# A change to a kernel

A Trainium2 kernel in raw Bass. Each change is traced through the code before it is run; then its result is given, and at the end why.

## The inputs

From the reference program:

~~~python
D_MODEL = 1024
BATCH = 1
SEQ = 1024
DEPTH = 1
D_MIX = D_MODEL
D_SGU = D_MIX // 2
SGU_GROUPS = 4
SGU_GROUP_DIM = D_SGU // SGU_GROUPS
CHUNK = 128
N_HEADS = 8
HEAD_DIM = (D_MIX - D_SGU) // N_HEADS
N_KV_HEADS = 2
GQA_GROUP = N_HEADS // N_KV_HEADS
ROT_DIM = HEAD_DIM // 4
ROPE_THETA = 500000.0
IDX_HEADS = 8
IDX_DIM = 64
TOPK_MAX = 256
Q_BLOCK = 128
D_FF = 4 * D_MODEL
EPS = 1e-6
COL_SIZES = (D_SGU, D_SGU,
             N_HEADS * HEAD_DIM,
             N_KV_HEADS * HEAD_DIM,
             N_KV_HEADS * HEAD_DIM,
             IDX_HEADS * IDX_DIM,
             IDX_DIM,
             IDX_HEADS)
D_IN = sum(COL_SIZES)
_first_inputs = first_inputs
_narrow_inputs = first_inputs
RWKV_WIDTH = D_MODEL // 2
RWKV_HEAD = 64
RWKV_HEADS = RWKV_WIDTH // RWKV_HEAD
DECAY_LORA = 64
AAA_LORA = 64
GATE_LORA = 128
LNX_EPS = 64e-5
DECAY_SCALE = math.exp(-0.5)
SSM_WIDTH = D_MODEL // 2
SSM_GROUP = 16
SSM_GROUPS = SSM_WIDTH // SSM_GROUP
SSM_STATE = 64
def setup_inputs(seed=0):
    out = dict(first_inputs(seed))
    for name, value in second_inputs(seed + 1).items():
        if name != "x":
            out[name + "_2"] = value
    return out
def setup_inputs(seed=0):
    import zlib
    import numpy as np
    out = dict(_drawn_inputs(seed))
    spreads = {}
    factors = {}
    for name, (base, spread) in spreads.items():
        noise = np.random.default_rng([zlib.crc32(name.encode()), seed]).standard_normal(out[name].shape)
        drawn = base * np.exp(spread * noise) if base else spread * noise
        out[name] = __import__('jax').numpy.asarray(drawn.astype(out[name].dtype))
    for name, factor in factors.items():
        out[name] = (out[name] * factor).astype(out[name].dtype)
    return out
~~~

## The kernel

This version passes the check below. Parts that the changes do not touch are left out, as marked.

~~~python
from contextlib import ExitStack, nullcontext
import numpy as np
import concourse.bass as bass
from concourse import mybir
P = 128
S = 1024
D = 1024
HALF = 512
KT = D // P
NT = S // P
D_SGU = 512
HEADS = 8
HD = 64
TOPK = 256
# ... lines 15 to 61 left out
        self.sem = nc.alloc_semaphore(name) if ctx is None else ctx.enter_context(nc.semaphore(name))
# ... lines 63 to 67 left out
        self.sem, self.of, self.base, self.every = of.sem, of, base, every
    def at(self, count):
        return self.of.n + self.base + self.every * count
class Core:
    def __init__(self, nc, ctx, dram):
        self.nc, self.ctx, self.dram = nc, ctx, dram
        self.names, self.shared, self.passing = {}, {}, None
        self.ring_order, self.ring_turn = [], 0
        self.psum = ctx.enter_context(nc.psum_tensor("psum", [P, 8, HALF], F32))
# ... lines 77 to 99 left out
        self.dve_done = self.flag("dve_done")
        self.pool_done = self.flag("pool_done")
# ... lines 102 to 104 left out
    def sbuf(self, ctx, name, shape, dt=F32):
        n = self.names[name] = self.names.get(name, 0) + 1
        return ctx.enter_context(self.nc.sbuf_tensor(name if n == 1 else f"{name}_{n}", shape, dt))
# ... lines 108 to 116 left out
    def shared_flag(self, name):
        if name not in self.shared:
            self.shared[name] = Signal(self.nc, self.ctx, name)
        return self.shared[name]
# ... lines 121 to 125 left out
    def stay_busy(self, pe, bank, times):
        for _ in range(times):
            pe.matmul(self.psum[:, bank, 0:P], self.const("ident"), self.const("ident"), start=True, stop=True)
# ... lines 129 to 135 left out
    def const(self, name):
        at, n = CONST_AT[name]
        return self.consts[:, at:at + n]
class Chain:
    def __init__(self, eng, of):
        self.eng, self.of, self.n = eng, of, of.n
    def step(self, ins):
        ins.then_inc(self.of.sem, 1)
        self.n += 1
        return self.n
    def wait(self, n=None):
# ... lines 147 to 151 left out
    sem, value = chain
# ... lines 153 to 169 left out
def rms_norm(nc, K, ctx, src, tiles, out, gain, bias=None, add=None, size=None, eps="eps",
             side=None, store=None):
# ... lines 172 to 277 left out
def opening(nc, K, x, of, cos, sin, room, w_val):
    LATER = 2 * KT
    FIRST_BY_PE, ALTERNATE = KT + 1, 3
    psum = K.psum
    with ExitStack() as ctx:
# ... lines 283 to 285 left out
        part, row, sq = room[:, 0, :], room[0:1, 1, :], room[:, 2:4, :]
# ... lines 287 to 297 left out
        _, after = K.turn_of_ring()
# ... lines 299 to 308 left out
        with nc.Block(no_gpsimd_drain=True) as block:
# ... lines 310 to 368 left out
            def _(dve):
                c = Chain(dve, K.dve_done)
                def add_slab(i):
# ... lines 372 to 377 left out
                    else:
                        dve.wait_ge(slab_added.sem, i)
                        ins = dve.scalar_tensor_tensor(out=to, in0=w, scalar=silu_c[:, k:k + 1], in1=to,
# ... lines 381 to 387 left out
                c(dve.tensor_scalar(turns[:, P:2 * P], K.const("rope_swap"), 1.0, None, op0=ALU.mult, op1=ALU.add,
                                    accum_out=other_sign[:]))
# ... lines 390 to 419 left out
            def _(act):
# ... lines 421 to 438 left out
                act.wait_ge(K.dve_done.sem, at["angle"])
                act.activation(cos[:], sin[:], ACT.Abs).then_inc(K.act_done.sem, 1)
                act.wait_ge(K.act_done.sem, act0 + 2)
                act.activation(cos[:], cos[:], ACT.Sin, scale=-1.0, bias=quarter[:]).then_inc(K.act_done.sem, 1)
                act.activation(sin[:], sin[:], ACT.Sin).then_inc(K.act_done.sem, 1)
# ... lines 444 to 455 left out
SCORED = [7, 6, 5, 4, 3, 2]
SIGNED = 2
HALF_ULP = 2.0 ** -24 * (1 + 2.0 ** -20)
def score_at(b):
    return P * (b * (b + 1) // 2)
# ... lines 461 to 473 left out
def rotate_and_score(nc, K, x, parts, rot, cos, sin, packed, partner, score, val, w_idx, w_val, bits):
# ... lines 475 to 477 left out
    psum = K.psum
    used0, loaded0 = K.slab_used.n + RING, [f.n for f in K.slab_loaded]
    ahead, after = K.turn_of_ring()
# ... lines 481 to 485 left out
    with ExitStack() as ctx:
# ... lines 487 to 514 left out
        with nc.Block(no_gpsimd_drain=True) as block:
# ... lines 516 to 547 left out
            def _(pe):
# ... lines 549 to 562 left out
                pe.wait_ge(K.shared_flag("w_val_landed").sem, K.shared_flag("w_val_landed").n)
# ... lines 564 to 591 left out
            def _(act):
# ... lines 593 to 609 left out
                for t in range(N):
# ... lines 611 to 616 left out
                    act.activation(rot[:, t, :], two(2 * (t % 2)), ACT.Copy).then_inc(K.acc_free.sem, 1)
# ... lines 618 to 620 left out
            def _(pool):
# ... lines 622 to 629 left out
                def unpack(g):
                    pool.wait_ge(rotated, g + 1)
                    for n, t in enumerate(GROUPS[g]):
                        for h in range(2):
                            at = 2 * TURN * n + h * TURN
                            pool.dma_start(rot[h * HD:h * HD + TURN, t, :], packed[at:at + TURN, :]).then_inc(unpacked.sem, 16)
# ... lines 636 to 648 left out
                pool.memset(score[:, 0:score_at(2)], 0.0).then_inc(causal_done, 1)
# ... lines 650 to 654 left out
                pool.wait_ge(causal_done, 3 + len(SCORED))
            @block.vector
            def _(dve):
# ... lines 658 to 661 left out
                def rotate(g):
# ... lines 663 to 665 left out
                    dve.stream_shuffle(other[rows], packed[rows, :], PARTNER).then_inc(swapped, 1)
                    dve.wait_ge(swapped, g + 1)
                    dve.tensor_tensor(out=packed[rows, :], in0=packed[rows, :], in1=cos[rows, :], op=ALU.mult).then_inc(times_cos, 1)
                    dve.tensor_tensor(out=other[rows], in0=other[rows], in1=sin[rows, :], op=ALU.mult).then_inc(times_sin, 1)
                    dve.wait_ge(times_cos, g + 1)
                    dve.wait_ge(times_sin, g + 1)
                    dve.tensor_tensor(out=packed[rows, :], in0=packed[rows, :], in1=other[rows], op=ALU.subtract).then_inc(rotated, 1)
# ... lines 673 to 677 left out
                def add_mod(q):
# ... lines 679 to 689 left out
                    else:
                        dve.wait_ge(mod_added.sem, mod_added.n + q)
                        ins = dve.scalar_tensor_tensor(out=to, in0=slab, scalar=weight, in1=to, op0=ALU.mult,
                                                       op1=ALU.add)
                    ins.then_inc(mod_added.sem, 1)
                def add_head(i):
# ... lines 696 to 703 left out
                    else:
                        dve.wait_ge(score_added, i)
                        ins = dve.scalar_tensor_tensor(out=to, in0=relu(i), scalar=w, in1=to, op0=ALU.mult, op1=ALU.add)
# ... lines 707 to 736 left out
    K.tile_split.n += KT
    for t in range(N):
# ... lines 739 to 746 stand in the diff
    NARROW, FOLDS = TILES - 1, 3
    UNFOLDED = (0, 10, 11, 12, 13, 14, 15, 20, 21, 22, 26, 29)
    folded = [i for i in range(31) if i not in UNFOLDED]
    LEFT = (SCORED[NARROW] + 1) * P >> (FOLDS - 1)
    ours, theirs = slice(SIGNED, TILES), slice(0, SIGNED)
    slabs = 2 * RING
    ahead, after = K.turn_of_ring()
    assert ahead
    with ExitStack() as ctx:
# ... lines 756 to 762 left out
        power = K.sbuf(ctx, "minus_half", [P, 1])
        above = K.sbuf(ctx, "above", [P, 2, S], mybir.dt.uint8)
# ... lines 765 to 771 stand in the diff
        bias = K.sbuf(ctx, "b_spatial", [P, 4, P])
        ms = K.sbuf(ctx, "mean_squares", [P, NT, 4])
        marks = K.sbuf(ctx, "marks", [P, (SCORED[NARROW] + 1) * P])[:]
        partner = K.sbuf(ctx, "rot_partners", [P, S])
        mixed = [rot[:, 2 + m // 2, m % 2 * HALF:(m % 2 + 1) * HALF] for m in range(4)] * 2
        mixed[6:8] = [merged[:, 4, m * HALF:(m + 1) * HALF] for m in range(2)]
        gated_squares = [rot[:, o, :] for o in GATED_SQUARES]
        gated_squared = K.sq_ready
        scrap = mixed[0]
        used0, loaded0, load0 = K.slab_used.n, [f.n for f in K.slab_loaded], K.load_done.n
        pool0, pe0 = K.pool_done.n, K.pe_done.n
        mod_made = K.shared_flag("mod_added")
        (slab_rounded, slab_split, token_ready, token_gelued, gate_gelued, squared, mean_made, power_set, inverted, normed, mask_made,
         mix_ready, mix_biased, test_made, signs_counted, narrow_folded, rows_packed, rotated) = (K.flag(n).sem for n in (
# ... lines 786 to 791 left out
        with nc.Block(no_gpsimd_drain=True) as block:
            @block.sync
            def _(sp):
                sp.dma_start(w[:], K.dram["w_spatial"]).then_inc(K.load_done.sem, 16)
                sp.dma_start(bias[:], K.dram["b_spatial"].broadcast_to([P, 4, P])).then_inc(K.load_done.sem, 16)
                sp.wait_ge(K.shared_flag("rot_unpacked").sem, K.shared_flag("rot_unpacked").n)
                for n, t in enumerate(LAST_ROTATED):
                    for h in range(2):
                        at, of = (2 * n + h) * TURN, h * HD
                        sp.dma_start(packed[at:at + TURN, :], rot[of:of + TURN, t, :]).then_inc(rows_packed, 16)
# ... lines 802 to 810 left out
                for n, t in enumerate(LAST_ROTATED):
                    for h in range(2):
                        at = (2 * n + h) * TURN
                        sp.dma_start(rot[h * HD:h * HD + TURN, t, :], packed[at:at + TURN, :]).then_inc(unpacked.sem, 16)
            @block.tensor
            def _(pe):
# ... lines 817 to 855 left out
                def mix(g):
# ... lines 857 to 860 left out
                    for h in range(2):
                        for q in range(4):
# ... lines 863 to 868 stand in the diff
                for n in range(4):
                    for k in range(4):
# ... lines 871 to 882 left out
                mix(0)
                gate(2)
# ... lines 885 to 899 stand in the diff
                    act.wait_ge(K.slab_used.sem, used0 + RING + RING + t + 1)
                    act.wait_ge(K.pe_done.sem, pe0 + 1)
                    act.activation(zu[:, t, :], K.psum[:, 2 * t:2 * t + 2, :].rearrange("p b f -> p (b f)"),
                                   ACT.Gelu_apprx_tanh).then_inc(gate_gelued, 1)
                def square(n):
# ... lines 905 to 907 left out
                    for g in range(4):
                        ins = act.activation(scrap[:, g * P:(g + 1) * P], zv[:, n, g * P:(g + 1) * P], ACT.Square,
                                             accum_out=ms[:, n, g:g + 1])
# ... lines 911 to 924 left out
                def count_signs(i):
                    act.wait_ge(test_made, i + 1)
                    for j in range(SIGNED):
                        b = SCORED[j]
                        if i:
                            act.wait_ge(signs_counted, SIGNED * (i - 1) + j + 1)
# ... lines 931 to 942 stand in the diff
                        gelu(n)
                    if i in SQUARES:
                        square(SQUARES[i])
                    if i in ROUNDED:
# ... lines 947 to 955 stand in the diff
                    b, before = SCORED[NARROW], FOLDS * folded.index(i)
                    pool.wait_ge(test_made, i + 1)
                    pool.tensor_scalar(marks, score[:, score_at(b):score_at(b + 1)], test[:, NARROW:NARROW + 1].bitcast(F32),
                                       None, op0=ALU.is_ge).then_inc(narrow_folded, 1)
# ... lines 960 to 988 left out
                def rotate_last(part):
                    rows, other = packed[turned_rows, :], partner[turned_rows, :]
                    if part == 0:
                        pool.wait_ge(rows_packed, 6 * 16 * len(LAST_ROTATED))
                        ins = pool.tensor_tensor(out=rows, in0=rows, in1=cos[turned_rows, :], op=ALU.mult)
                    elif part == 1:
                        ins = pool.tensor_tensor(out=other, in0=other, in1=sin[turned_rows, :], op=ALU.mult)
                    else:
                        pool.wait_ge(rotated, 2)
                        ins = pool.tensor_tensor(out=rows, in0=rows, in1=other, op=ALU.subtract)
                    ins.then_inc(rotated, 1)
                def gated(m):
                    g, h = m // 2, m % 2
                    pool.wait_ge(mix_biased, m + 1)
                    pool.tensor_tensor(out=zu[:, g, h * HALF:(h + 1) * HALF], in0=mixed[m],
                                       in1=zu[:, g, h * HALF:(h + 1) * HALF], op=ALU.mult).then_inc(K.pool_done.sem, 1)
# ... lines 1005 to 1009 left out
                for i in range(31):
                    if i in folded:
                        fold_narrow(i)
                    else:
                        pool.wait_ge(test_made, i + 1)
# ... lines 1015 to 1022 left out
                    for n in SCALED.get(i, ()):
                        scale(n)
                    for t in REST.get(i, ()):
# ... lines 1026 to 1032 stand in the diff
            def _(dve):
                c = Chain(dve, K.dve_done)
                def add_bias(m):
                    g = m // 2
                    dve.wait_ge(mix_ready, m + 1)
                    if m in (4, 5):
                        dve.wait_ge(K.pool_done.sem, pool0 + m - 3)
                    dve.scalar_tensor_tensor(
# ... lines 1041 to 1043 left out
                        .then_inc(mix_biased, 1)
# ... lines 1045 to 1048 left out
                def count_above(j, limit, op=ALU.is_ge):
                    if counted[j % 2]:
                        c.wait(counted[j % 2])
                    counted[j % 2] = c.step(dve.tensor_scalar(
                        above[:, j % 2, 0:(SCORED[j] + 1) * P], keys(j), limit, None, op0=op, op1=ALU.add,
                        accum_out=count[:, j:j + 1]))
                    return counted[j % 2]
# ... lines 1056 to 1059 left out
                def count_folded(i):
                    dve.wait_ge(narrow_folded, FOLDS * (folded.index(i) + 1))
                    c.wait(counted[NARROW % 2])
                    counted[NARROW % 2] = c.step(dve.tensor_scalar(
                        above[:, NARROW % 2, 0:LEFT], marks[:, 0:LEFT], 1.0, None, op0=ALU.mult, op1=ALU.add,
                        accum_out=count[:, NARROW:NARROW + 1]))
# ... lines 1066 to 1075 left out
                def add_mod_bias():
# ... lines 1077 to 1081 left out
                    for first, gain in ((16, "g_post_mix"), (40, "g_post_ffn")):
                        ins = dve.tensor_tensor(out=K.mod[:, first:first + 8], in0=K.mod[:, first:first + 8],
# ... lines 1084 to 1106 left out
                c.wait(next_test(theirs, 30, tested))
                dve.sem_inc(test_made, 1)
                for i in range(31):
# ... lines 1110 to 1116 left out
                    taken = c.step(dve.scalar_tensor_tensor(out=take[:, ours], in0=count[:, ours], scalar=TOPK - 0.5,
                                                            in1=below[:, ours], op0=ALU.is_ge, op1=ALU.not_equal))
                    dve.wait_ge(signs_counted, SIGNED * (i + 1))
                    theirs_taken = c.step(dve.tensor_tensor(out=take[:, theirs], in0=count[:, theirs], in1=most[:],
                                                            op=ALU.is_le))
                    added = add_bit(ours, bit, taken)
                    theirs_added = add_bit(theirs, bit, theirs_taken)
                    if bit:
                        tested = next_test(ours, bit - 1, added)
                        next_test(theirs, bit - 1, theirs_added)
# ... lines 1127 to 1142 stand in the diff
    K.load_done.n += 32
    unpacked.n += 32 * len(LAST_ROTATED)
    K.pool_done.n += 6
    K.pe_done.n += 1
    K.sq_ready.n += len(GATED_SQUARES)
    mod_made.n += 1
# ... lines 1149 to 1155 stand in the diff
    steps = [(b, u) for b in order for u in range(HEADS)]
    pairs = len(steps) // 2
    EVICT, DIVIDE, SQUARE, MEAN, SCALE, STORE = 18, 19, 19, 20, 21, 23
    BY_TOKEN, TURN_Y, VALUES_FROM = 9, 11, 5
    banks = [(i, half) for i, (b, _) in enumerate(steps) for half in range(1 if b < 4 else 2)]
    bank_of = {step: n for n, step in enumerate(banks)}
    last_bank = [max(n for n, (of, _) in enumerate(banks) if of == i) for i in range(len(steps))]
# ... lines 1163 to 1170 left out
    with ExitStack() as ctx:
        logit = rot[:, 0:COPIES, :]
        above = K.sbuf(ctx, "above", [P, S], mybir.dt.uint8)
        equal, rank = K.sbuf(ctx, "equal", [P, S]), K.sbuf(ctx, "rank", [P, S])
        count, need = K.sbuf(ctx, "count", [P, 1]), K.sbuf(ctx, "ties_needed", [P, 1])
# ... lines 1176 to 1179 left out
        y = K.sbuf(ctx, "y_by_token", [P, 2, HEADS, HD])
        scrap = K.sbuf(ctx, "square_out", [P, HEADS * HD])
# ... lines 1182 to 1188 left out
             "y_turned", "y_stored", "power_set", "gated_gain_taken"))
        psum = K.psum
# ... lines 1191 to 1196 stand in the diff
                return psum[:, bank, 0:n]
            return psum[:, bank:bank + 2, :].rearrange("p b f -> p (b f)")[:, 0:n]
        def wait_copied(eng, n):
            eng.wait_ge(p_copied[copier(n)], copied_by[n])
        def turned_bank(n):
# ... lines 1202 to 1204 left out
            return (turned[:, (i // HEADS) % 2, k:k + width, u % 2, u // 2, :],
                    psum[:, TURNED + n % 2, 0:width * P].rearrange("p (k t) -> p k t", t=P))
        def copies_of(i, who):
# ... lines 1208 to 1216 stand in the diff
            if steps[i][0] < 4:
                return [LOGITS + i % 4]
# ... lines 1219 to 1223 left out
        def wait_turned(eng, n):
            i = banks[n][0]
            eng.wait_ge(p_turned, n + 1)
            if i >= 2 * HEADS:
                eng.wait_ge(pv_ready, i // HEADS - 1)
        with nc.Block(no_gpsimd_drain=True) as block:
            @block.gpsimd
            def _(pool):
                for h in range(2):
                    half = gated[:, 3, h * HALF:(h + 1) * HALF]
                    pool.tensor_tensor(out=half, in0=out[:, 0, h * HALF:(h + 1) * HALF], in1=half, op=ALU.mult) \
                        .then_inc(K.pool_done.sem, 1)
# ... lines 1236 to 1243 stand in the diff
                wait_ties(pool, 1)
                for t in range(4):
                    pool.wait_ge(gain_taken, t + 1)
                    pool.tensor_tensor(out=gated[:, t, :], in0=gated[:, t, :], in1=gated_root, op=ALU.mult) \
                        .then_inc(gated_normed.sem, 1)
# ... lines 1249 to 1254 left out
            def _(pe):
# ... lines 1256 to 1297 left out
                def by_token(a):
                    pe.wait_ge(y_evicted, a + 1)
                    for j in range(4):
                        mm = pe.transpose(psum[:, VALUES + a % 2, j * P:(j + 1) * P], y_t[:, a % 2, j * P:(j + 1) * P],
                                          K.const("ident"))
                    mm.then_inc(y_by_token, 1)
                def turn_y(a):
                    pe.wait_ge(y_scaled, a + 1)
                    flat = y[:, a % 2].rearrange("p h d -> p (h d)")
                    for j in range(4):
# ... lines 1308 to 1319 stand in the diff
                    if p < pairs:
                        logits(p)
                    if p < 4:
                        K.stay_busy(pe, LOGITS + 1, 3)
                    if 1 <= p <= pairs:
                        turn(2 * p - 2)
                    if p == VALUES_FROM:
                        pe.wait_ge(gated_rooted.sem, gated_rooted.n + 1)
                    if VALUES_FROM <= p <= pairs:
                        values((p - VALUES_FROM) // 4, (p - VALUES_FROM) % 4)
                    if p == pairs + 1:
                        for part in range(4):
# ... lines 1332 to 1339 stand in the diff
                        turn_y(a)
            @block.scalar
            def _(act):
                def exponentials(i):
                    b, u = steps[i]
                    a, n = i // HEADS, (b + 1) * P
# ... lines 1346 to 1348 left out
                    act.activation(logit[:, i % COPIES, 0:n], logit[:, i % COPIES, 0:n], ACT.Exp, scale=-1.0,
                                   bias=low[:, a % 2, u:u + 1], accum_out=total[:, a % SUMS, u:u + 1]) \
# ... lines 1351 to 1354 left out
                def mean_square(a):
# ... lines 1356 to 1358 left out
                    act.activation(scrap[:], y[:, a % 2].rearrange("p h d -> p (h d)"), ACT.Square,
                                   accum_out=ms[:, a % 2:a % 2 + 1]).then_inc(y_squared, 1)
                def log_gated():
                    act.wait_ge(gated_summed.sem, gated_summed.n + 1)
                    act.activation(gated_root, psum[:, GATED_SUM:GATED_SUM + 2, :].rearrange("p b f -> p (b f)"), ACT.Ln,
                                   scale=1.0 / D_SGU, bias=K.col("eps")).then_inc(gated_rooted.sem, 1)
                def root_gated():
                    act.wait_ge(gated_rooted.sem, gated_rooted.n + 1)
                    act.activation(gated_root, gated_root, ACT.Exp, scale=-0.5).then_inc(gated_rooted.sem, 1)
# ... lines 1368 to 1376 stand in the diff
                        root_gated()
                    for n in copies_of(i - 1, 0):
# ... lines 1379 to 1381 left out
                    for a in due(i, EVICT, HEADS):
                        evict(a)
                    for a in due(i, SQUARE, HEADS):
                        mean_square(a)
            @block.vector
            def _(dve):
# ... lines 1388 to 1393 stand in the diff
                    if part == 0:
                        c(dve.tensor_scalar(above[:, 0:n], s, found_j, None, op0=ALU.is_gt, op1=ALU.add,
                                            accum_out=count[:]))
                    if part == 1:
                        c(dve.tensor_scalar(same, s, found_j, AWAY, op0=ALU.not_equal, op1=ALU.mult))
                    if part == 2:
                        c(dve.tensor_scalar(need[:], count[:], -AWAY, AWAY * TOPK, op0=ALU.mult, op1=ALU.add))
                        c(dve.tensor_tensor_scan(at, away[:].broadcast_to([P, n]), same, 0.0, ALU.add, ALU.subtract))
                    if part == 3:
                        c(dve.scalar_tensor_tensor(out=same, in0=at, scalar=need[:], in1=same, op0=ALU.subtract,
                                                   op1=ALU.min))
# ... lines 1405 to 1411 stand in the diff
                    if u == 0 and b in SCORED:
                        c.wait(selected[a - 1])
                    dve.wait_ge(logits_ready, i + 1)
                    if i >= COPIES:
                        dve.wait_ge(p_turned, last_bank[i - COPIES] + 1)
                    dve.tensor_tensor_reduce(out=logit[:, i % COPIES, 0:n], in0=keys(logit_banks(i)[0], n),
                                             in1=never[:, score_at(b):score_at(b + 1)], scale=-HD ** -0.5,
                                             scalar=3.0e38, op0=ALU.add, op1=ALU.min,
                                             accum_out=low[:, a % 2, u:u + 1]).then_inc(logits_masked, 1)
                def divide(a):
                    dve.wait_ge(exp_done, HEADS * (a + 1))
# ... lines 1423 to 1430 left out
                def mean(a):
                    m = ms[:, a % 2:a % 2 + 1]
                    dve.wait_ge(y_squared, a + 1)
                    dve.tensor_scalar(m, m, 1.0 / (HEADS * HD), EPS, op0=ALU.mult, op1=ALU.add).then_inc(mean_made, 1)
# ... lines 1435 to 1439 left out
                def store(a):
                    b = order[a]
                    dve.wait_ge(y_turned, a + 1)
                    dve.tensor_tensor(out=out[:, :, b * P:(b + 1) * P],
# ... lines 1444 to 1450 stand in the diff
                    if i % 2:
                        for n in copies_of(i - 2, 1):
                            to, of = turned_bank(n)
                            wait_turned(dve, n)
                            dve.tensor_copy(to, of).then_inc(copied_by_dve, 1)
                    if i // HEADS < len(SCORED):
                        select(i // HEADS, i % HEADS)
                    for a in due(i, DIVIDE, HEADS):
                        divide(a)
                    for a in due(i, MEAN, HEADS):
                        mean(a)
                    for a in due(i, SCALE, HEADS):
                        scale(a)
# ... lines 1464 to 1470 stand in the diff
    SLOTS, REC = 6, 7 * HALF
    x_kept, p1_kept_dram, hid_dram, s2_dram = kept
    ahead, after = K.turn_of_ring()
    assert ahead
    halves = (slice(0, HALF), slice(HALF, S))
    (x, x_operand), (room, room_operand), (hid_b, hid_operand) = x_twin, room_twin, hid_twin
    psum = K.psum
    ones = K.const("ones")
# ... lines 1479 to 1518 left out
    with ExitStack() as ctx:
        pairs, pairs_operand = K.twin(ctx, "h_half", [P, 2 * KT * HALF])
        parts, parts_operand = K.twin(ctx, "weight_parts", [P, 4 * KT * P])
# ... lines 1522 to 1647 left out
        with nc.Block(no_gpsimd_drain=True) if shared_block is None else nullcontext(shared_block) as block:
# ... lines 1649 to 1810 left out
            def _(pe):
# ... lines 1812 to 1869 left out
                def sum_squares(bank, group, begins=True, idle=0):
                    many = SQUARES[group][1]
                    for i in range(many):
                        j = begin[group] + i
                        K.stay_busy(pe, 4, idle)
                        wait(pe, sq_made, j + 1)
                        sum_of(bank, sq_at(j), begins=begins and i == 0, ends=i == many - 1).then_inc(sq_summed.sem, 1)
# ... lines 1877 to 1893 left out
                def up(what, i):
                    side, slot, of, bank = {
# ... lines 1896 to 2334 left out
            def _(dve):
# ... lines 2336 to 2352 left out
                def step(ins):
                    made[0] += 1
                    ins.then_inc(tmp_made.sem, 1)
# ... lines 2356 to 2405 left out
                def rest_of_first_h(k):
# ... lines 2407 to 2409 left out
                    if bias is None:
                        ins = dve.tensor_tensor(out=low, in0=of, in1=high, op=ALU.subtract)
                    else:
                        ins = dve.scalar_tensor_tensor(out=low, in0=of, scalar=bias(k), in1=high, op0=ALU.add, op1=ALU.subtract)
# ... lines 2414 to 2418 left out
                def make_term(of, a, b, sign=None):
                    if sign is None:
                        ins = dve.tensor_tensor(out=wide(of[2]), in0=a, in1=b, op=ALU.subtract)
                    else:
                        ins = dve.scalar_tensor_tensor(out=wide(of[2]), in0=a, scalar=-1.0, in1=b, op0=ALU.mult, op1=ALU.subtract)
# ... lines 2424 to 2749 left out
ALPHA, RHO, BETA, KAPPA, BETA_END, KAPPA_END, V_PART, N_PARTS = 0, 1, 2, 3, 4, 5, 6, 7
SHIFT_ORDER = (13, 12) + tuple(first + j for j in range(WT) for first in (0, 4, 8))
def shift_and_features(nc, K, h, parts, parts_dram, decay_dram, gate_dram, mag, s5_dram, w_ahead, block):
# ... lines 2753 to 2756 left out
    psum = K.psum
# ... lines 2758 to 2762 left out
    ahead, after = K.turn_of_ring()
# ... lines 2764 to 2783 left out
    with ExitStack() as ctx:
# ... lines 2785 to 2796 left out
        dt, are, small, em, theta, turns, cos, sin, half, t0, t1, nr, ar, ai, rden, cr, ci = (
# ... lines 2798 to 2886 left out
                    done(("before", j, g), dve.tensor_tensor(out=tmp[:, g, :], in0=run[:, g, :], in1=rate[:, g, :],
                                                             op=ALU.subtract))
# ... lines 2889 to 3347 left out
                    act.wait_ge(dve_sem, dve_at["before", j, g])
# ... lines 3349 to 3426 left out
def rwkv_chunks(nc, K, parts_dram, con, decay, y, bonus, gate, room, more_room, u_tokens, u_dram, block, w_parts):
    H, LEVELS = HEADS, 4
    TURNS = 4
    with ExitStack() as ctx:
# ... lines 3431 to 3450 left out
        parts = room.rearrange("p a s -> p (a s)")[:, 0:2 * N_PARTS * W2] \
# ... lines 3452 to 3474 left out
        psum = K.psum
# ... lines 3476 to 3500 left out
        with nullcontext():
# ... lines 3502 to 3518 left out
            def _(pe):
# ... lines 3520 to 3616 left out
                def grow(n, lv):
# ... lines 3618 to 3875 left out
            def _(dve):
# ... lines 3877 to 3940 left out
                def make_rho(n):
                    dve.wait_ge(maps_ready, n + 1)
                    for c in range(2):
                        ins = dve.tensor_tensor(out=rho[:, c], in0=bank_heads(4 + c, P)[:, :, 0:CH],
                                                in1=parts[:, n % 2, RHO, :, chunk(c)], op=ALU.add)
                    ins.then_inc(rho_made, 1)
                def make_y(n):
                    dve.wait_ge(inside_copied, 2 * n + 2)
                    dve.wait_ge(y_ready, n + 1)
                    for c in range(2):
                        at = y[:, :, n * P + c * CH:n * P + (c + 1) * CH]
                        ins = dve.tensor_tensor(out=at, in0=bank_heads(5)[:, c * WT:(c + 1) * WT, :], in1=at, op=ALU.add)
                    ins.then_inc(y_made, 1)
                def scale_y(n):
                    dve.wait_ge(rooted, n + 1)
                    dve.wait_ge(squared, n + 1)
                    for j in range(WT):
                        at = y[:, j, tokens(n)]
                        ins = dve.scalar_tensor_tensor(out=at, in0=at, scalar=K.col("lnx_w", j),
# ... lines 3960 to 4024 left out
            def _(pool):
# ... lines 4026 to 4041 left out
                def decays(n):
                    if n:
                        pool.wait_ge(m_made, n)
                    for c in range(2):
                        ins = pool.tensor_tensor(
# ... lines 4047 to 4075 left out
    ahead, after = K.turn_of_ring()
# ... lines 4077 to 4153 left out
def rwkv_output(nc, K, out, y, parts, w_parts, g_a, gate_dram, s5, s5_dram, u_dram, last_tile, block):
# ... lines 4155 to 4158 left out
    psum = K.psum
    used0, loaded0 = K.slab_used.n + RING, [f.n for f in K.slab_loaded]
    high0, split0, tile0, xhigh0 = K.slab_high.n, K.slab_split.n, K.tile_split.n, K.tile_high.n
    free0, gated0, load0, pool0 = K.acc_free.n + 2, K.posted.n + 2, K.load_done.n, K.pool_done.n
    ahead, after = K.turn_of_ring()
# ... lines 4164 to 4299 left out
def ssm_blocks(nc, K, s5, u, y, block):
    mag, table, q, win_t, toeplitz = s5
    N, B, QUADS = SSM_TILES, BLOCK, SSM_TILES // 4
    psum = K.psum
    with ExitStack() as ctx:
# ... lines 4305 to 4317 left out
        with nullcontext():
# ... lines 4319 to 4359 left out
            def _(pe):
# ... lines 4361 to 4369 left out
                def state_inputs(four):
                    pe.wait_ge(u_copied, 2 * four + 2)
                    if four >= 2:
                        pe.wait_ge(K.dve_done.sem, at["turned", four - 2])
# ... lines 4374 to 4391 left out
                def add_states(four):
                    if four == 0:
                        pe.wait_ge(q_landed.sem, q_landed.n + 16)
                    for o in range(2):
                        pe.wait_ge(K.dve_done.sem, at["states", four, o])
# ... lines 4397 to 4462 left out
def combine(nc, K, ya, yb, ys, gate, gate_dram, last_four, block):
# ... lines 4464 to 4470 left out
    psum = K.psum
    weights = [K.dram["w_glu"][n // 2 + KT * (n % 2)] for n in range(N)]
    ahead, after = K.turn_of_ring()
# ... lines 4474 to 4478 left out
    with ExitStack() as ctx:
# ... lines 4480 to 4483 left out
        gated, mixed, half_ready, half_passed = (K.flag(n).sem for n in (
# ... lines 4485 to 4488 left out
        with nullcontext():
# ... lines 4490 to 4569 left out
            def _(dve):
# ... lines 4571 to 4576 left out
                def gate_value(t):
                    dve.wait_ge(landed[t // 2].sem, landed0[t // 2] + 16)
                    dve.wait_ge(K.acc_free.sem, accfree0 + 2 * t + 1)
                    dve.tensor_tensor(out=yb[:, t, :], in0=yb[:, t, :], in1=gate[:, t, :], op=ALU.mult).then_inc(gated, 1)
                def mix(t, cols, count):
                    dve.wait_ge(gated, t + 1)
# ... lines 4583 to 4609 left out
def build(nc, dram):
    with ExitStack() as ctx:
        K = Core(nc, ctx, dram)
        full, narrow = KT * P, WT * P
        K.ring_order = [
            (dram["w_ada"], full), ([dram["w_rot"][t] for t in ROT_ORDER], full), (dram["w_v"], full),
            (dram["w_out"], full), ([dram["w_shift"][t] for t in SHIFT_ORDER], full), (dram["w_u2"], full),
            (dram["w_rwkv_proj"], narrow), ([dram["w_glu"][n // 2 + KT * (n % 2)] for n in range(2 * KT)], narrow),
            (dram["w_out2"], full),
        ]
        K.passing = []
        x_t = dram["x"].rearrange("(t p) s -> p t s", p=P)
        merged, merged_operand = K.twin(ctx, "merged", [P, KT, S])
        with ExitStack() as proj:
            rot = K.sbuf(proj, "q_k_qi_ki", [P, 10, S])
            val = K.sbuf(proj, "values", [P, NT, P])
            w_idx = K.sbuf(proj, "w_idx", [P, NT, HEADS])
# ... lines 4627 to 4632 stand in the diff
                    parts = K.pair(inner, "h", [P, KT, S])
# ... lines 4634 to 4641 stand in the diff
            ("x_kept", (P, KT, S)), ("first_products", (FT // 2, P, HALF)), ("hidden_terms", (FT // 2, P, 7 * HALF)),
            ("weight_sums", (FT // 2, P, HALF)))] for n in range(2)]
        mag = K.sbuf(ctx, "magnitude", [P, SSM_TILES])
        shared = ExitStack()
        block = shared.enter_context(nc.Block(no_gpsimd_drain=True))
        with ExitStack() as mid:
            x2 = K.twin(mid, "x2", [P, KT, S])
            o, o_operand = K.twin(mid, "o", [P, FT // 2, HALF])
            w_ahead = mix_and_ffn(nc, K, x2, (merged, merged_operand), (o, o_operand), dram["w_out"], x_t, dram["w_ff1"], dram["w_ff2"], lambda t: K.mod[:, 32 + t:33 + t],
# ... lines 4651 to 4659 left out
            parts = x2[1][:], o_operand[:].rearrange("p (t a) f -> p t (a f)", a=2)
# ... lines 4661 to 4805 left out
    name, shape = _OUT
# ... lines 4807 to 4810 left out
~~~

## The check

Each version is built for the chip and then run in the instruction-level simulator with its race detector on. The run must end, and the outputs must be finite and agree with the reference within bounds. A version can fail by a data race, a semaphore race, a deadlock, NaN or inf, wrong values, a read of memory that it has not written, or a refusal by the build. The simulator fills memory that was never written with NaN and refuses most reads of bytes that still belong to an earlier tile. The race detector takes semaphore waits and drains, with what follows from them, as order. Queue order serves between TensorE's matmuls and transposes, except in the row-tile case below; on another engine it does not order a compute instruction's write after an earlier compute instruction's read, whatever the distance. It also counts as data races, when nothing orders them, two engines on one PSUM bank and 32-partition quadrant, reads included; two matmuls from different row tiles of one tiling mode into one bank and quadrant; and two Pool instructions in which different Q7 cores both read or both write the same 16 partitions, the cores being counted from each operand's start partition. A wait on an engine's compute instruction covers its earlier compute instructions. Most reads of SBUF or PSUM bytes last written under another tensor's name are refused, padding included.

## Change 1, to the kernel above

~~~diff
--- before.py
+++ after.py
@@ -739,8 +739,8 @@
         K.slab_loaded[t % RING].n += 16
     for q in range(FIRST_BY_RING, LATER):
         K.slab_loaded[2 + q % 2].n += 16
-GATED_SQUARES, GATED_SUM = (0, 1, 4), 0
-def select_and_gate(nc, K, parts, merged, score, bits, rot, found, cos, sin, packed):
+GATED_SQUARES, GATED_SUM = (0, 1), 0
+def select_and_gate(nc, K, parts, merged, score, bits, rot, found, side, cos, sin, packed):
     high, low = parts
     zu = merged[:, 0:4, :]
     TILES = len(SCORED)
@@ -765,7 +765,7 @@
         signs = K.sbuf(ctx, "signs", [P, SIGNED, S], mybir.dt.bfloat16)
         count = K.sbuf(ctx, "count", [P, TILES])
         below = K.sbuf(ctx, "below_zero", [P, TILES])
-        most, side, grow = (K.sbuf(ctx, n, [P, SIGNED]) for n in ("most_less", "side", "to_next"))
+        most = K.sbuf(ctx, "most_less", [P, SIGNED])
         take, sign, test, top = (ints(n, [P, TILES]) for n in ("bit_taken", "sign_bits", "test_bits", "top_bit"))
         step = ints("step_bits", [P, 31, TILES])
         w = K.sbuf(ctx, "w_spatial", [P, 4, P])
@@ -863,6 +863,13 @@
                             mm = pe.matmul(K.psum[:, 2 * g + h, q * P:(q + 1) * P], zv[:, h * 4 + q, g * P:(g + 1) * P],
                                            w[:, g, :], start=True, stop=True)
                         mm.then_inc(mix_ready, 1)
+                def sum_squares(t):
+                    if t == 0:
+                        pe.wait_ge(mix_biased, 2)
+                    pe.wait_ge(gated_squared.sem, gated_squared.n + t + 1)
+                    for h in range(2):
+                        pe.matmul(K.psum[:, GATED_SUM + h, :], K.const("ones"), gated_squares[t][:, h * HALF:(h + 1) * HALF],
+                                  start=(t == 0), stop=False)
                 for n in range(4):
                     for k in range(4, KT):
                         tokens(n, k, 4, 3)
@@ -885,15 +892,11 @@
                 mix(1)
                 gate(3)
                 mix(2)
-                pe.wait_ge(mix_biased, 1)
-                K.stay_busy(pe, 0, 20)
+                sum_squares(0)
+                pe.wait_ge(mix_biased, 3)
+                K.stay_busy(pe, 2, 6)
                 mix(3)
-                pe.wait_ge(mix_biased, 4)
-                for t, squares in enumerate(gated_squares):
-                    pe.wait_ge(gated_squared.sem, gated_squared.n + t + 1)
-                    for h in range(2):
-                        pe.matmul(K.psum[:, GATED_SUM + h, :], K.const("ones"), squares[:, h * HALF:(h + 1) * HALF],
-                                  start=(t == 0), stop=False)
+                sum_squares(1)
             @block.scalar
             def _(act):
                 def gelu_gate(t):
@@ -931,12 +934,16 @@
                         act.activation(signs[:, j, 0:(b + 1) * P], score[:, score_at(b):score_at(b + 1)], ACT.Sign,
                                        scale=side[:, j:j + 1], bias=test[:, j:j + 1].bitcast(F32),
                                        accum_out=count[:, j:j + 1]).then_inc(signs_counted, 1)
+                def square_gated(t):
+                    act.wait_ge(K.pool_done.sem, pool0 + 2 * t + 2)
+                    act.activation(gated_squares[t], zu[:, t, :], ACT.Square).then_inc(gated_squared.sem, 1)
                 round_slab(0)
                 round_slab(1)
                 act.activation(scrap[:, 0:1], K.col("eps"), ACT.Gelu_apprx_tanh)
                 GELUS = {2: (0,), 3: (1,), 5: (2, 3), 10: (4,), 11: (5,), 15: (6, 7)}
                 SQUARES = {4: 0, 6: 1, 7: 2, 8: 3, 12: 4, 16: 5, 17: 6, 18: 7}
                 ROUNDED, GATES = {13: 0, 14: 1, 20: 2, 21: 3}, {19: 0, 22: 1, 25: 2, 29: 3}
+                GATED_SQUARED = {28: 0, 30: 1}
                 for i in range(31):
                     count_signs(i)
                     for n in GELUS.get(i, ()):
@@ -947,9 +954,8 @@
                         round_half(ROUNDED[i])
                     if i in GATES:
                         gelu_gate(GATES[i])
-                for t, squares in enumerate(gated_squares):
-                    act.wait_ge(K.pool_done.sem, pool0 + 2 * t + 2)
-                    act.activation(squares, zu[:, t, :], ACT.Square).then_inc(gated_squared.sem, 1)
+                    if i in GATED_SQUARED:
+                        square_gated(GATED_SQUARED[i])
             @block.gpsimd
             def _(pool):
                 def fold_narrow(i):
@@ -1026,7 +1032,6 @@
                         rest_of_half(t)
                     for m in GATED.get(i, ()):
                         gated(m)
-                pool.wait_ge(test_made, 32)
                 gated(4)
                 gated(5)
             @block.vector
@@ -1127,16 +1132,7 @@
                         c.wait()
                         dve.sem_inc(test_made, 1)
                 c.wait()
-                c(dve.tensor_tensor(out=found[:, theirs], in0=found[:, theirs], in1=top[:, theirs], op=ALU.bitwise_or))
-                dve.sem_inc(test_made, 1)
-                for j in range(SIGNED):
-                    count_above(j, found[:, j:j + 1].bitcast(F32), ALU.is_gt)
-                c(dve.scalar_tensor_tensor(out=grow[:], in0=found[:, theirs].bitcast(F32), scalar=-HALF_ULP, in1=side[:],
-                                           op0=ALU.mult, op1=ALU.mult))
-                c(dve.scalar_tensor_tensor(out=grow[:], in0=count[:, theirs], scalar=TOPK - 0.5, in1=grow[:],
-                                           op0=ALU.is_ge, op1=ALU.mult))
-                c(dve.tensor_tensor(out=found[:, theirs].bitcast(F32), in0=found[:, theirs].bitcast(F32), in1=grow[:],
-                                    op=ALU.add))
+                c.step(dve.tensor_tensor(out=found[:, theirs], in0=found[:, theirs], in1=top[:, theirs], op=ALU.bitwise_or))
                 K.dve_done.n = c.n
                 add_bias(6)
                 add_bias(7)
@@ -1149,7 +1145,7 @@
     K.slab_used.n += slabs
     for f in K.slab_loaded:
         f.n += 32
-def attend(nc, K, rot, val, never, found, out, gated):
+def attend(nc, K, rot, val, never, found, side, out, gated):
     LOGITS, TURNED, VALUES = 4, 2, 0
     COPIES, SUMS = 4, 4
     order = [1] + SCORED + [0]
@@ -1191,6 +1187,7 @@
         p_copied = (copied_by_act, copied_by_dve)
         gated_squares = turned[:, 1].rearrange("p k g j t -> p (k g j t)")[:, 0:S]
         gated_root = rot[:, COPIES, :]
+        squares_of = {2: gated_root, 3: gated_squares}
         gated_squared, gated_summed, gated_rooted, gated_normed = K.sq_ready, K.sq_used, K.root_ready, K.scaled
         def keys(bank, n):
             if n <= HALF:
@@ -1208,9 +1205,11 @@
             if not 0 <= i < len(steps):
                 return []
             return [n for n in range(bank_of[(i, 0)], last_bank[i] + 1) if copier(n) == who]
-        tie_steps, before_ties = 6, K.dve_done.n + 1
-        def wait_ties(eng, a):
-            eng.wait_ge(K.dve_done.sem, before_ties + tie_steps * (a + 1))
+        tie_steps, settle_steps, before_ties = 6, 4, K.dve_done.n + 1
+        def ties_of(j):
+            return before_ties + tie_steps * (j + 1) + settle_steps * min(j + 1, SIGNED)
+        def wait_ties(eng, j):
+            eng.wait_ge(K.dve_done.sem, ties_of(j))
         def logit_banks(i):
             if i < HEADS:
                 return [LOGITS + 2 * (i % 2)]
@@ -1236,8 +1235,8 @@
                 pool.memset(power[:], -0.5).then_inc(power_set, 1)
                 wait_ties(pool, 0)
                 for t in range(4):
-                    if t == 3:
-                        pool.wait_ge(gated_squared.sem, gated_squared.n + 1)
+                    if t in squares_of:
+                        pool.wait_ge(gated_squared.sem, gated_squared.n + t - 1)
                     pool.tensor_scalar(gated[:, t, :], gated[:, t, :], K.col("g_out_sgu", t), None, op0=ALU.mult) \
                         .then_inc(gain_taken, 1)
                 pool.wait_ge(gated_rooted.sem, gated_rooted.n + 2)
@@ -1308,12 +1307,13 @@
                         mm = pe.transpose(psum[:, VALUES + a % 2, j * P:(j + 1) * P], flat[:, j * P:(j + 1) * P],
                                           K.const("ident"))
                     mm.then_inc(y_turned, 1)
-                def sum_gated():
-                    pe.wait_ge(gated_squared.sem, gated_squared.n + 1)
+                def sum_gated(t):
+                    pe.wait_ge(gated_squared.sem, gated_squared.n + t - 1)
                     for h in range(2):
-                        mm = pe.matmul(psum[:, GATED_SUM + h, :], K.const("ones"), gated_squares[:, h * HALF:(h + 1) * HALF],
-                                       start=False, stop=True)
-                    mm.then_inc(gated_summed.sem, 1)
+                        mm = pe.matmul(psum[:, GATED_SUM + h, :], K.const("ones"),
+                                       squares_of[t][:, h * HALF:(h + 1) * HALF], start=False, stop=(t == 3))
+                    if t == 3:
+                        mm.then_inc(gated_summed.sem, 1)
                 for name in ("rot_unpacked", "rot_last_unpacked"):
                     pe.wait_ge(K.shared_flag(name).sem, K.shared_flag(name).n)
                 for p in range(pairs + 5):
@@ -1332,8 +1332,8 @@
                             values(NT - 1, part)
                     if 1 <= p <= pairs:
                         turn(2 * p - 1)
-                    if p == 2:
-                        sum_gated()
+                    if p in (1, 2):
+                        sum_gated(p + 1)
                     for a in due(p, BY_TOKEN, 4):
                         by_token(a)
                     for a in due(p, TURN_Y, 4):
@@ -1368,9 +1368,10 @@
                 for i in range(len(steps) + 8):
                     if i < len(steps):
                         exponentials(i)
-                    if i == 3:
-                        act.wait_ge(K.pool_done.sem, K.pool_done.n + 2)
-                        act.activation(gated_squares, gated[:, 3, :], ACT.Square).then_inc(gated_squared.sem, 1)
+                    if i in (1, 3):
+                        act.wait_ge(K.pool_done.sem, K.pool_done.n + i - 1)
+                        act.activation(squares_of[2 + i // 2], gated[:, 2 + i // 2, :], ACT.Square) \
+                            .then_inc(gated_squared.sem, 1)
                     if i == 5:
                         log_gated()
                     if i == 9:
@@ -1388,6 +1389,15 @@
                 c = Chain(dve, K.dve_done)
                 selected = []
                 c(dve.memset(away[:], AWAY))
+                def settle(j):
+                    n, found_j = (SCORED[j] + 1) * P, found[:, j:j + 1].bitcast(F32)
+                    c(dve.tensor_scalar(above[:, 0:n], never[:, score_at(SCORED[j]):score_at(SCORED[j] + 1)], found_j, None,
+                                        op0=ALU.is_gt, op1=ALU.add, accum_out=count[:]))
+                    c(dve.scalar_tensor_tensor(out=need[:], in0=found_j, scalar=-HALF_ULP, in1=side[:, j:j + 1],
+                                               op0=ALU.mult, op1=ALU.mult))
+                    c(dve.scalar_tensor_tensor(out=need[:], in0=count[:], scalar=TOPK - 0.5, in1=need[:],
+                                               op0=ALU.is_ge, op1=ALU.mult))
+                    c(dve.tensor_tensor(out=found_j, in0=found_j, in1=need[:], op=ALU.add))
                 def select(j, part):
                     s, n = never[:, score_at(SCORED[j]):score_at(SCORED[j] + 1)], (SCORED[j] + 1) * P
                     found_j, same, at = found[:, j:j + 1].bitcast(F32), equal[:, 0:n], rank[:, 0:n]
@@ -1405,7 +1415,7 @@
                     if part == 4:
                         c(dve.scalar_tensor_tensor(out=s, in0=s, scalar=found_j, in1=same, op0=ALU.is_le, op1=ALU.mult))
                         selected.append(c.n)
-                        assert c.n == before_ties + tie_steps * (j + 1)
+                        assert c.n == ties_of(j)
                 def mask(i):
                     b, u = steps[i]
                     a, n = i // HEADS, (b + 1) * P
@@ -1444,7 +1454,12 @@
                                       in0=psum[:, VALUES + a % 2, :].rearrange("p (j t) -> p j t", t=P),
                                       in1=K.col("g_out_attn", 0, 4).unsqueeze(2).broadcast_to([P, 4, P]),
                                       op=ALU.mult).then_inc(y_stored, 1)
+                last_rows_back = K.shared_flag("rot_last_unpacked")
+                dve.wait_ge(last_rows_back.sem, last_rows_back.n)
+                settle(0)
                 for i in range(len(steps) + 10):
+                    if i == HEADS - 3:
+                        settle(1)
                     if i < len(steps) and i % 2 == 0:
                         mask(i)
                         mask(i + 1)
@@ -1464,7 +1479,7 @@
                     for a in due(i, STORE, HEADS):
                         store(a)
                 K.dve_done.n = c.n
-        for f, n in ((gated_squared, 1), (gated_summed, 1), (gated_rooted, 2), (gated_normed, 4), (K.pool_done, 2)):
+        for f, n in ((gated_squared, 2), (gated_summed, 1), (gated_rooted, 2), (gated_normed, 4), (K.pool_done, 2)):
             f.n += n
 def mix_and_ffn(nc, K, x_twin, room_twin, hid_twin, weights, x_from, w_up, w_down, gain, bias, first, x_dram, kept, out=None, shared_block=None):
     OUTS, MIX, PAIRS, STEPS = 4, 2 * KT, FT // 2, 56
@@ -4627,6 +4642,7 @@
             score = K.sbuf(proj, "score", [P, score_at(NT)])
             bits = K.sbuf(proj, "bit_table", [P, 2, 31], I32)
             found = K.sbuf(proj, "found_bits", [P, len(SCORED)], I32)
+            side = K.sbuf(proj, "side", [P, SIGNED])
             with ExitStack() as angles:
                 cos, sin, packed = (K.sbuf(angles, name, [P, S]) for name in ("cos", "sin", "rot_rows"))
                 with ExitStack() as inner:
@@ -4634,8 +4650,8 @@
                     w_val = score[:, 0:KT * 136].rearrange("p (k f) -> p k f", k=KT)
                     opening(nc, K, merged, x_t, cos, sin, rot, w_val)
                     rotate_and_score(nc, K, merged, parts, rot, cos, sin, packed, score[:, 0:S], score, val, w_idx, w_val, bits)
-                select_and_gate(nc, K, parts, merged, score, bits, rot, found, cos, sin, packed)
-            attend(nc, K, rot, val, score, found, merged[:, 4:8, :], merged[:, 0:4, :])
+                select_and_gate(nc, K, parts, merged, score, bits, rot, found, side, cos, sin, packed)
+            attend(nc, K, rot, val, score, found, side, merged[:, 4:8, :], merged[:, 0:4, :])
         K.clear_passing()
         x3 = nc.dram_tensor("x3", (P, KT, S), F32).ap()
         kept = [[nc.dram_tensor(f"{name}_{n}", shape, F32).ap() for name, shape in (
~~~

### Trace

1. The hunks, in order.
 - `GATED_SQUARES` drops from `(0, 1, 4)` to `(0, 1)`, and `select_and_gate` gains the parameter `side`.
 - `side` and `grow` leave its allocations; `most` stays.
 - PE gets `sum_squares(t)` on banks 0 and 1. `sum_squares(0)` goes before `mix(3)`, and busy work moves from bank 0 to bank 2 (6 times). `sum_squares(1)` comes last.
 - ACT squares at i=28 and i=30 instead of after its loop.
 - Pool loses `wait_ge(test_made, 32)` before `gated(4)`.
 - DVE keeps only the OR into `found`, as `c.step`. The tie settlement moves to `attend` as `settle(j)`, 4 steps each.
 - `attend` takes `side`, squares tile 2 into `gated_root` and tile 3 into `gated_squares`, changes `ties_of`, and makes DVE wait on `rot_last_unpacked`. Sq_ready there grows by 2.
 - `side` is allocated in `proj`.

2. PE, banks 0 and 1. Do the sums start while bank 0 or 1 is still being read? `add_bias(m)` waits `mix_ready` m+1, and `mix(g)` writes bank 2g+h, so banks 0 and 1 belong to m=0 and 1. `pe.wait_ge(mix_biased, 2)` covers both reads. Bank 2 belongs to m=2, and `pe.wait_ge(mix_biased, 3)` precedes the busy matmuls there. `mix(3)` writes banks 6 and 7.

3. The accumulation. The t=0 matmuls carry `start=True`; t=1, 2 and 3 carry `start=False`. A second start in bank 0 or 1 in between would clear the written bits, as the Trainium skill's PSUM page says. Between them stand busy work on bank 2, `mix(3)` on 6 and 7, then in `attend` busy work on bank 5, turns on banks from 2, and logits from 4. `values` on bank 0 begins at p=5, behind `gated_rooted.n + 1`. The group is whole: tiles 0, 1, 2, 3.

4. Deadlock in `select_and_gate`? ACT at i=28 waits `pool0 + 2`, that is `gated(0)` and `gated(1)`; these need `mix_biased` 2, from `mix(0)`, which PE issues before `gate(2)`. `gate(3)` and `mix(2)` are issued before `sum_squares(0)`, so `gelu_gate(3)` at ACT i=29 does not need the sum. PE then waits for the i=28 square, and `mix(3)` follows. ACT at i=30 waits `pool0 + 4`, `gated(3)`, whose mix is `mix(1)`, also earlier; `count_signs(30)` has already been issued. The remaining link is where DVE calls `add_bias(0)` and `add_bias(1)`, and where `GATED` puts the first products. Those lines are left out. If they came after DVE's `wait_ge(signs_counted, 60)` at i=29, ACT would hang at i=28; nothing printed shows that.

5. Is `rot[:, 0]` or `rot[:, 1]` in use at i=28? `mixed` takes rot 2 and 3, `scrap` is rot 2. `zv` has eight 512-wide rows; its definition is left out. `mixed[6:8]` lands in `merged[:, 4]` only after `mix(3)`. The SP transfers touch `LAST_ROTATED` tiles, not listed; `attend` uses rot 0 to 4 as scratch, so live rotated tiles must lie higher. No printed access collides.

6. Pool's removed wait. What did it order? `gated(4)` waits `mix_biased` 5, reads `mixed[4]`, and writes `zu[:, 2]`. The bias result is ordered by that wait. The ACT gelu into `zu[:, 2]` was read out of banks 4 and 5 before `mix(2)` could refill them; the waits inside `mix` are left out and unchanged. No operand is shared with DVE's selection tail. `test_made` now peaks at 1+30=31, and the largest surviving wait is 31, at i=30. That closes the count.

7. The last `found` update is only `c.step`. Can `settle(0)` read it early? `K.dve_done.n = c.n` includes it. `attend` builds a new Chain and runs `c(dve.memset(away[:], AWAY))`; the calling form is left out, but `select` relies on it to wait after each step, and a wait to that count needs the OR's increment too. `found` is therefore finished.

8. Counts in `attend`. With base B=`K.dve_done.n`, the memset gives B+1=`before_ties`. `settle(0)` adds 4. `select(0, ·)` adds 1+1+2+1+1=6 over i=0..4, total before+10; `ties_of(0)`=before+6+4. `settle(1)` runs at i=5, then select 1 ends at i=12 with before+20; `ties_of(1)`=before+12+8. Select 2: before+26=18+8. Select 5: before+44=36+8. The assert holds.

9. Data of `settle`. `above`, `count` and `need` are free at i=5, since select 0 finished at i=4. Column 1 of `found` is first needed at i=8. `never` for tile j is masked in place only in part 4 of its own select, so the count sees raw scores. The formula is the former one by column: found × -HALF_ULP × side, kept if count ≥ 255.5. The operands are SBUF columns on DVE, all legal.

10. New early writes. `above` and the others are allocated where cos, sin and packed stood, and an outgoing SP transfer may still read `packed`. Formerly DVE reached these buffers only behind `logits_ready`, thus behind PE's wait. Now `dve.wait_ge(last_rows_back.sem, last_rows_back.n)` precedes `settle(0)`; its total has grown by `32 * len(LAST_ROTATED)`, all 16-unit completions. The `away` memset was before any such wait already.

11. `side` across scopes. It is allocated in `proj` before `angles`, so it stays live and under one name during `attend`. Its writer is in left-out DVE lines, before `count_signs` uses it. Growth is 8 bytes before padding; no total can be formed.

12. Squares in `attend`. ACT at i=1 waits `K.pool_done.n + 0`, which after `+= 6` means `gated(5)` is complete, and writes `gated_root` (rot 4). At i=3 it waits +2. PE `sum_gated(2)` at p=1 waits n+1, `sum_gated(3)` at p=2 waits n+2; Pool's gain writes for t=2 and 3 wait the same values. `log_gated` overwrites `gated_root` after `gated_summed`, incremented by the last t=3 matmul; the TensorE page of the Trainium skill states matmuls complete in program order, so t=2's read is over.

13. A hang there? ACT i=1 needs mask 1, whose logits came at p=0; the square is issued before the copies. PE p=1 issues logits for 2 and 3 and both turns before `sum_gated(2)`. ACT i=3 needs mask 3, from p=1. No cycle forms.

14. Old squares in rot 0 and 1: the PE reads carry no increment, but DVE's mask writes wait `logits_ready` from a later PE instruction, which covers them.

15. Weighing. No printed line yields a fault. The riskiest new access is `settle(0)` writing over the old `packed` bytes, closed by the `last_rows_back` wait. The residual risks are the unseen placement of the first biases against ACT's i=28 wait, and unseen uses of rot 0 and 1. The forecast is a pass.

Verdict before the run: it passes the check (chance of passing: 80 in 100).

### Result

The version failed with a data race.

~~~text
RaceCondition: Single-core race (core 0)
WRITE(q_k_qi_ki) without proper synchronization with prior op READ(q_k_qi_ki) which is Pool instruction #209, but this WRITE is only synchronized with Pool instructions through #208.
Prior Instruction I-2651 :  PL TensorTensor wait:S[mix_biased]>=5 out=[dt.float32@merged_set+2048:[[8192, 128], [1, 512]]] in=[dt.float32@q_k_qi_ki_set+2048:[[10240, 128], [1, 512]], dt.float32@merged_set+2048:[[8192, 128], [1, 512]]] op=AluOpType.mult  update:S[pool_done]++1
Current Instruction I-4637 : DVE TENSOR_TENSOR_REDUCE_ADD_MIN wait:S[logits_ready]>=3 out=[dt.float32@q_k_qi_ki_set+2048:[[10240, 128], [1, 256]], dt.float32@minus_max_set+2:[[16, 128], [1, 1]]] in=[dt.float32@psum_set+2048:[[4096, 128], [1, 256]], dt.float32@score_set+128:[[4608, 128], [1, 256]], 300000000000000000000000000000000000000, -0.125] isa_opcode=174 verify=True op_name=TENSOR_TENSOR_REDUCE_ADD_MIN rd1_en=True subdim=0 shape=CustomDveShape.TTSS imm2=0.0 row=1 perf_max=0 stateful=False 
~~~

## Why change 1 failed

Another version passed the same check. Against the failing version:

~~~diff
--- before.py
+++ after.py
@@ -1422,6 +1422,8 @@
                     if u == 0 and b in SCORED:
                         c.wait(selected[a - 1])
                     dve.wait_ge(logits_ready, i + 1)
+                    if i == 2:
+                        dve.wait_ge(K.pool_done.sem, K.pool_done.n)
                     if i >= COPIES:
                         dve.wait_ge(p_turned, last_bank[i - COPIES] + 1)
                     dve.tensor_tensor_reduce(out=logit[:, i % COPIES, 0:n], in0=keys(logit_banks(i)[0], n),
~~~

The message names a Pool read and a DVE write. The read is `gated(4)`: `in0=mixed[m]`, and `mixed[4]` is the first half of tile 2 of `rot`, element offset 2048. The write is `mask(2)` into `logit[:, i % COPIES, 0:n]`, offset 2048, 256 columns, after `logits_ready` 3.

In the passing kernel the third entry of `GATED_SQUARES` made ACT wait for `pool0 + 6`. PE then waited for that square before it reached `attend`, so every `logits_ready` implied that `gated(4)` and `gated(5)` had finished. With two entries the highest such wait is `pool0 + 4`, which ends at `gated(3)`. The new ACT wait at i=1 does ask for six, but PE meets its result in `sum_gated(2)`, after `logits(1)`, which yields `logits_ready` 3. No wait printed on DVE's path supplies the edge.

The repair's `dve.wait_ge(K.pool_done.sem, K.pool_done.n)` at i=2 asks for all six products, so it cures the race. The rule, that a cross-engine write after a read needs a semaphore path, comes from the message and from the Trainium skill's "Trainium Architecture — The Big Picture", which calls unsynchronized access a real hazard. On a chip a late Pool could multiply logits instead of the biased mix. How often is not run.

The trace in hindsight. Step 5 recorded that `mixed` takes rot 2 and 3, but asked only about rot 0 and 1 at i=28 and closed with "No printed access collides." Step 14 again checked only rot 0 and 1 against DVE's mask writes. It was assumed that `logits_ready` still covered everything done in the previous block.

Step 6 looked at what the deleted `test_made` wait ordered, and never listed the other removed edge: ACT's `pool0 + 2 * t + 2` at t=2, with PE's wait for the third square. Multiplying `mixed` out gives `mixed[4]` in rot 2, `logit = rot[:, 0:COPIES, :]` makes `mask(2)` its next writer, and the PE loop prints `logits(p)` ahead of `sum_gated(p + 1)`. Step 12 found the wait for six products on ACT, yet did not ask whether DVE's second pair of masks stood behind it. Step 15's "No printed line yields a fault" was therefore false, since the printed lines show both accesses and the lost wait.

The counts of steps 7 and 8 hold.

To carry over. When a change drops the last item of a wait loop or moves it into a later block, list every buffer whose earlier readers that item's wait covered, and find a path from each reader to the buffer's next writer on its own engine.
